# A change to a kernel

A Trainium2 kernel in raw Bass. Each change is traced through the code before it is run; then its result is given, and at the end why.

## The inputs

From the reference program:

~~~python
D_MODEL = 1024
BATCH = 1
SEQ = 512
DEPTH = 1
ATTN_HEADS = 8
HEAD_DIM = 64
ATTN_WIDTH = ATTN_HEADS * HEAD_DIM
IDX_HEADS = 8
IDX_DIM = 64
TOPK_MAX = 256
Q_BLOCK = 128
POOL_WINDOWS = (2, 4, 8, 16)
POOL_GROUPS = len(POOL_WINDOWS)
POOL_WIDTH = D_MODEL - ATTN_WIDTH
POOL_GROUP_DIM = POOL_WIDTH // POOL_GROUPS
REL_BUCKETS = 32
REL_MAX_DIST = 128
N_GROUPS = 4
EXPERTS_PER_GROUP = 8
N_EXPERTS = N_GROUPS * EXPERTS_PER_GROUP
TOP_K_INNER = 2
D_EXPERT = 256
LN_EPS = 1e-5
DEEPNORM_ALPHA = (2 * DEPTH) ** 0.25
DEEPNORM_BETA = (8 * DEPTH) ** -0.25
Q_OFF = 0
K_OFF = Q_OFF + ATTN_WIDTH
V_OFF = K_OFF + ATTN_WIDTH
IQ_OFF = V_OFF + ATTN_WIDTH
IK_OFF = IQ_OFF + IDX_HEADS * IDX_DIM
IW_OFF = IK_OFF + IDX_DIM
P_OFF = IW_OFF + IDX_HEADS
IN_WIDTH = P_OFF + POOL_WIDTH
kernel_name = 'hybrid_dsa_pool_hmoe_deepnorm'
_drawn_inputs = setup_inputs
def setup_inputs(seed: int = 0) -> dict:
    key = jax.random.key(seed)
    ks = jax.random.split(key, 17)
    nrm = lambda k, shape, s: jax.random.normal(k, shape, jnp.float32) * s
    col_scale = jnp.ones((IN_WIDTH,), jnp.float32).at[V_OFF:IQ_OFF].set(DEEPNORM_BETA)
    return {
        'x': nrm(ks[0], (BATCH, SEQ, D_MODEL), 1.0),
        'w_in': nrm(ks[1], (DEPTH, D_MODEL, IN_WIDTH), D_MODEL ** -0.5) * col_scale,
        'w_pool': nrm(ks[2], (DEPTH, POOL_GROUPS, POOL_GROUP_DIM, POOL_GROUP_DIM), POOL_GROUP_DIM ** -0.5),
        'pool_scale': 1.0 + nrm(ks[3], (DEPTH, POOL_WIDTH), 0.05),
        'w_out': nrm(ks[4], (DEPTH, D_MODEL, D_MODEL), D_MODEL ** -0.5) * DEEPNORM_BETA,
        'rel_bias': nrm(ks[5], (REL_BUCKETS, ATTN_HEADS), 0.5),
        'ln1_g': 1.0 + nrm(ks[6], (DEPTH, D_MODEL), 0.05),
        'ln1_b': nrm(ks[7], (DEPTH, D_MODEL), 0.02),
        'w_r1': nrm(ks[8], (DEPTH, D_MODEL, N_GROUPS), D_MODEL ** -0.5),
        'b_r1': nrm(ks[9], (DEPTH, N_GROUPS), 0.01),
        'w_r2': nrm(ks[10], (DEPTH, D_MODEL, N_EXPERTS), D_MODEL ** -0.5),
        'b_r2': nrm(ks[11], (DEPTH, N_EXPERTS), 0.01),
        'w_gate': nrm(ks[12], (DEPTH, N_EXPERTS, D_MODEL, D_EXPERT), D_MODEL ** -0.5),
        'w_up': nrm(ks[13], (DEPTH, N_EXPERTS, D_MODEL, D_EXPERT), D_MODEL ** -0.5),
        'w_down': nrm(ks[14], (DEPTH, N_EXPERTS, D_EXPERT, D_MODEL), D_EXPERT ** -0.5) * DEEPNORM_BETA,
        'ln2_g': 1.0 + nrm(ks[15], (DEPTH, D_MODEL), 0.05),
        'ln2_b': nrm(ks[16], (DEPTH, D_MODEL), 0.02),
    }
def setup_inputs(seed=0):
    import zlib
    import numpy as np
    out = dict(_drawn_inputs(seed))
    spreads = {}
    factors = {'pool_scale': 3.225, 'rel_bias': 2.778, 'b_r1': 29.891, 'b_r2': 8.0, 'ln2_b': 2.861}
    for name, (base, spread) in spreads.items():
        noise = np.random.default_rng([zlib.crc32(name.encode()), seed]).standard_normal(out[name].shape)
        drawn = base * np.exp(spread * noise) if base else spread * noise
        out[name] = __import__('jax').numpy.asarray(drawn.astype(out[name].dtype))
    for name, factor in factors.items():
        out[name] = (out[name] * factor).astype(out[name].dtype)
    return out
~~~

## The kernel

This version passes the check below. Parts that the changes do not touch are left out, as marked.

~~~python
import math
from contextlib import ExitStack
import numpy as np
import concourse.bass as bass
from concourse import mybir
F32 = mybir.dt.float32
F32R = mybir.dt.float32r
BF16 = mybir.dt.bfloat16
U32 = mybir.dt.uint32
I32 = mybir.dt.int32
ALU = mybir.AluOpType
ACT = mybir.ActivationFunctionType
AX = mybir.AxisListType
P = 128
SEQ = 512
D = 1024
NT = SEQ // P
KD = D // P
HEADS = 8
HD = 64
AW = HEADS * HD
NA = AW // P
TOPK = min(256, SEQ // 4)
WINDOWS = (2, 4, 8, 16)
PAD = WINDOWS[-1]
BUCKETS = 32
MAX_DIST = 128
Q_OFF, K_OFF, V_OFF, IQ_OFF = 0, AW, 2 * AW, 3 * AW
IK_OFF = IQ_OFF + AW
IW_OFF = IK_OFF + HD
U_OFF = IW_OFF + HEADS
GROUPS = 4
PER_GROUP = 8
NE = GROUPS * PER_GROUP
DE = 256
ME = DE // P
CAP = 64
SLOTS = 6
PAIRS = NE // 2
LAST = PAIRS - 1
KEPT = 2
STORED = PAIRS - KEPT
PLACE = 4
PAIR_SLOTS = ((2, 3), (1, 0), (4, 5))
EPS = 1e-5
ALPHA = 2.0 ** 0.25
BIG = 1e30
UNUSED = 4096
NONCAUSAL = -1e38
TAKEN = -3e38
TW = SEQ + P
SCALE = HD ** -0.5
def bucket_onehot():
    n = np.maximum(SEQ - 1 - np.arange(TW), 0)
    half = BUCKETS // 2
    nf = np.maximum(n, 1).astype(np.float32)
    large = half + (np.log(nf / np.float32(half)) / np.float32(math.log(MAX_DIST / half)) * np.float32(BUCKETS - half)).astype(np.int32)
    b = np.where(n < half, n, np.minimum(large, BUCKETS - 1))
    return (b[None, :] == np.arange(BUCKETS)[:, None]).astype(np.float32)
def head_counts():
    t = np.arange(PAD) + 1
    return np.stack([w / np.minimum(t, w) for w in WINDOWS]).astype(np.float32)
def layer_kernel(nc, x, w_in, w_pool, pool_scale, w_out, rel_bias, ln1_g, ln1_b, w_r1, b_r1, w_r2, b_r2,
                 w_gate, w_up, w_down, ln2_g, ln2_b, onehot, headfix, out):
    ctx = ExitStack()
    with ctx:
        base = [(nc.sbuf_base + 63) // 64 * 64]
        KB = 1024
        T_LAG, PV_LAG = 4, 6
        LG = 7
        def at(name, offset, shape, dt=F32):
            return nc.alloc_sbuf_tensor_at(name, [P, *shape], dt, offset=base[0] + offset)
        SLOT = 3 * KD * DE * 4
# ... lines 74 to 95 left out
        RB = KD * AW * 4
# ... lines 97 to 112 left out
        OSLOT = 4
# ... lines 114 to 125 left out
        hT = [at(f"hT{i}", o + 4 * KB * i, [KD, P]) for i in range(2)]
# ... lines 127 to 146 left out
        def small(name, shape, dt=F32):
            n = int(np.prod(shape)) * (2 if dt == BF16 else 4)
            t = at(name, cursor[0], shape, dt)
            cursor[0] += (n + 31) // 32 * 32
            return t
        ident = small("ident", [P])
# ... lines 153 to 198 left out
        earlier = small("earlier", [NT + 1, NE])
# ... lines 200 to 213 left out
        bank = [ctx.enter_context(nc.psum_tensor(f"bank{i}", [P, 512], F32)) for i in range(8)]
        y_dram = nc.dram_tensor("y_rows", (2 * SEQ, D), F32, kind="Internal").ap()
        h_dram = nc.dram_tensor("h_rows", (SEQ, D), F32, kind="Internal").ap()
        row_dram = nc.dram_tensor("bias_rows", (P, HEADS, TW), F32, kind="Internal")
        def sem(name):
            return ctx.enter_context(nc.semaphore(name))
# ... lines 220 to 233 left out
        dve_chain = sem("dve_chain")
# ... lines 235 to 268 left out
        pv_ps = sem("pv_ps")
        attn_high = sem("attn_high")
        attn_sb = sem("attn_sb")
        out_ps = sem("out_ps")
        res_ready = sem("res_ready")
        var_ready = sem("var_ready")
        std_ready = sem("std_ready")
        scale_ready = sem("scale_ready")
        norm_ready = sem("norm_ready")
        h_stored = sem("h_stored")
        place_ready = sem("place_ready")
        placeT_ps = sem("placeT_ps")
        placeT_ready = sem("placeT_ready")
        last_ps = sem("last_ps")
        by_weight_ready = sem("by_weight_ready")
        mean_ready = sem("mean_ready")
        std2_ready = sem("std2_ready")
        h_ready = sem("h_ready")
        out_ready = sem("out_ready")
        hT_ps = sem("hT_ps")
        hT_ready = sem("hT_ready")
        hT_ready_dve = sem("hT_ready_dve")
        router_ps = sem("router_ps")
        router_sb = sem("router_sb")
        top_ready = sem("top_ready")
        gate_exp = sem("gate_exp")
        hot_ready = sem("hot_ready")
        earlier_ready = sem("earlier_ready")
        rank_ps = sem("rank_ps")
        hot_tok_ready = sem("hot_tok_ready")
        rank1_ready = sem("rank1_ready")
        at_rank_ready = sem("at_rank_ready")
        list_ps = sem("list_ps")
        list_ready = sem("list_ready")
        row_to_ready = sem("row_to_ready")
        xe_clear = sem("xe_clear")
        zero_ready = sem("zero_ready")
# ... lines 306 to 336 left out
        IQ, U, Q, K, V = range(5)
# ... lines 338 to 341 left out
        LATE = len(tiles) - 2
# ... lines 343 to 352 left out
        NU = len(units)
        def keys(b):
            return P * (b + 1)
        def half_rows(n):
            return slice(CAP * n, CAP * n + CAP)
        def tile_parts(i):
            kind, m = tiles[i]
            if kind == "ik":
                return wik[:, :, :], wt_high[0][:, :, 0:HD + HEADS], wik_low[:, :, :]
            cols = slice(P * m, P * m + P)
            return (ring[ring_of[kind]][:, :, cols], wt_high[i % 2][:, :, :],
                    ring_low[ring_of[kind]][:, :, cols])
        FIRST_SPLIT = 16
        mixes = [8, 10, 12, 14]
        def split_of_wo(u):
            c = u // 2 - FIRST_SPLIT // 2
            return None if u % 2 or not 0 <= c < KD else (c // 2, slice(D // 2 * (c % 2), D // 2 * (c % 2) + D // 2))
        FOUR_BANKS = 10
        def qk_bank(u):
            return u % 4 if u // 2 >= FOUR_BANKS else u % 2
        def pT_of(u):
            return pT[u % 4]
        EARLY_ROUNDS = 14
        FIRST_V = tile_no[(V, 0)]
        pooled_after = [tile_no[(U, 1)], tile_no[(U, 2)], tile_no[(U, 3)], tile_no[(Q, 1)]]
        def half(hh):
            return slice(HD * (hh % 2), HD * (hh % 2) + HD)
        SMALLS = 8 + NA
        LAST_BANKS = ((0, 1), (2, 6), (3, 7), (4, 5))
        block = ctx.enter_context(nc.Block())
        @block.sync
        def _(sp):
# ... lines 385 to 403 left out
            def load_group(g):
                sp.wait_ge(proj_ps, tile_no[(g - 3, NA - 1)] + 1)
                sp.dma_start(ring[ring_of[g]][:, :, :], win[:, :, group_cols[g]:group_cols[g] + AW]).then_inc(group_in[ring_of[g]], 16)
            sp.wait_ge(row_ready, 2)
            sp.dma_start(row_dram.ap().rearrange("c h j -> h c j"), brow[0:HEADS, :].unsqueeze(1).to_broadcast([HEADS, P, TW])).then_inc(row_out, 16)
            load_group(K)
            sp.wait_ge(row_out, 16)
# ... lines 411 to 419 left out
            def load_gate_up(e, j, loaded):
                for s, src in enumerate((w_gate, w_up)):
                    sp.dma_start(wgu[j][:, s, :, :], src[0, bass.ds(e, 1), :, :].rearrange("o (p k) f -> p (o k) f", p=P)).then_inc(loaded, 16)
            def load_down(e, j, loaded):
                sp.dma_start(wd[j][:, :, :], w_down[0, bass.ds(e, 1), :, :].rearrange("o (p m) n -> p (o m) n", p=P)).then_inc(loaded, 16)
            def load_expert(e):
                j = PAIR_SLOTS[e // 2 % 3][e % 2]
                load_gate_up(e, j, gu_in_slot[j])
                load_down(e, j, down_in_slot[j])
            sp.wait_ge(zero_ready, 2)
            sp.dma_start(y_dram.rearrange("(p a) (b n) -> p (a b) n", p=P, n=D // 4),
                         zero[:, :].unsqueeze(1).to_broadcast([P, 2 * SEQ * 4 // P, D // 4])).then_inc(y_zeroed, 16)
            sp.wait_ge(attn_sb, NT)
            def load_x_again(t):
                for i in range(2):
                    sp.dma_start(x_again[t % 2][i][:, :], xv[t][:, D // 2 * i:D // 2 * (i + 1)]).then_inc(x_again_in[t % 2], 16)
            load_x_again(0)
            load_x_again(1)
            for e in (0, 1, 2):
                load_expert(e)
            def store_h(t):
                sp.wait_ge(h_ready, t + 1)
                sp.dma_start(h_dram[P * t:P * t + P, :], h[:, t, :]).then_inc(h_stored, 16)
            for t in range(2):
                sp.wait_ge(res_ready, t + 1)
                load_x_again(t + 2)
                store_h(t)
            sp.wait_ge(out_ps, NT)
            load_expert(3)
            store_h(2)
            load_gate_up(4, PAIR_SLOTS[2][0], gu_in_slot[PAIR_SLOTS[2][0]])
            store_h(3)
            load_down(4, PAIR_SLOTS[2][0], down_in_slot[PAIR_SLOTS[2][0]])
            sp.wait_ge(gathered[0], 16)
            load_expert(5)
            def next_gate_up(p):
                sp.wait_ge(gu_ps, p + 1)
                for n in range(2):
                    j = PAIR_SLOTS[p % 3][n]
                    load_gate_up(2 * (p + 3) + n, j, gu_in_slot[j])
            def next_down(p):
                sp.wait_ge(y_ps, 2 * p + 2)
                for n in range(2):
                    j = PAIR_SLOTS[p % 3][n]
                    load_down(2 * (p + 3) + n, j, down_in_slot[j])
# ... lines 465 to 492 left out
        def _(pool):
            n = [0]
            def link(ins):
                n[0] += 1
                ins.then_inc(pool_chain, 1)
                pool.wait_ge(pool_chain, n[0])
# ... lines 499 to 512 left out
            pool.iota(tok[:, :, :], pattern=[[P, NT], [SEQ, 2]], base=-UNUSED, channel_multiplier=1,
                      allow_small_or_imprecise_dtypes=True).then_inc(consts_ready, 1)
            pool.memset(zero[:, :], 0.0).then_inc(zero_ready, 1)
            pool.memset(eps_t[:, :], EPS / ALPHA ** 2).then_inc(zero_ready, 1)
            def tile_low(i):
                if i < FIRST_V:
                    raw, high, low = tile_parts(i)
                    pool.wait_ge(wt_high_ready, i + 1)
                    pool.tensor_tensor(low, raw, high.bitcast(F32), ALU.subtract).then_inc(wt_low_ready, 1)
# ... lines 522 to 540 left out
            def value_low(c):
                pool.wait_ge(v_high_ready, c + 1)
                pool.tensor_tensor(ring_low[ring_of[V]][:, 2 * c:2 * c + 2, :], ring[ring_of[V]][:, 2 * c:2 * c + 2, :],
                                   v_high[:, 2 * c:2 * c + 2, :].bitcast(F32), ALU.subtract).then_inc(v_low_ready, 1)
# ... lines 545 to 555 left out
            def bias_mask(u):
                b, hh = units[u]
                if b == 0 or hh % 2:
                    return
                pool.wait_ge(keep_ready, b)
                if u < HEADS + 4:
                    pool.wait_ge(relu_used, len(score_no))
                else:
                    pool.wait_ge(logit_ready, u - 3)
                pool.tensor_tensor(bm[u % 4][:, 0:keys(b)], bias8[:, hh, SEQ - keys(b):], keep[b][:, :], ALU.add).then_inc(bm_ready, 1)
            pool.wait_ge(bias_ready, HEADS)
            for u in range(NU):
                b, hh = units[u]
                if u + 3 < NU:
                    bias_mask(u + 3)
                pool.wait_ge(rinv_ready, u + 1)
                p = lg[u % LG][:, 0:keys(b)]
                pool.tensor_scalar(p, p, rinv[:, u % 8:u % 8 + 1], 1.0, ALU.mult, ALU.mult).then_inc(prob_ready, 1)
                if split_of_wo(u) and u % 4:
                    k, cols = split_of_wo(u)
                    pool.wait_ge(wo_high_ready, KD // 2 + u // 2 - FIRST_SPLIT // 2 + 1)
                    pool.tensor_tensor(wo_low[0][:, k, cols], wo[0][:, k, cols], wo_high[k][:, cols].bitcast(F32),
                                       ALU.subtract).then_inc(wo_low_pool, 1)
            pool.wait_ge(ln1_in, 32)
            for t in range(NT):
                pool.wait_ge(norm_ready, t + 1)
                pool.wait_ge(hT_ps, t + 1)
                link(pool.tensor_tensor(h[:, t, :], h[:, t, :], g1[:, :], ALU.mult))
                pool.tensor_tensor(h[:, t, :], h[:, t, :], b1[:, :], ALU.add).then_inc(h_ready, 1)
            pool.wait_ge(out_ps, NT)
            for i in range(2):
                pool.memset(xe[i][:, :], 0.0).then_inc(xe_clear, 1)
            pool.wait_ge(xe_clear, 2)
            pool.wait_ge(list_ready, 1)
            pool.wait_ge(h_stored, 16 * NT)
            def gather(p):
                i = p % 2
                if p >= 2:
                    pool.wait_ge(xeT_ps, 2 * (p - 2) + 2)
                pool.indirect_dma_start(out=xe[i][:, :], out_offset=None, in_=h_dram,
                                        in_offset=bass.IndirectOffsetOnAxis(ap=row_from[:, p:p + 1], axis=0),
                                        bounds_check=SEQ - 1, oob_is_err=False).then_inc(gathered[i], 16)
            def store_y(p):
                pool.wait_ge(y_lo, p + 1)
                pool.wait_ge(y_hi, p + 1)
                pool.indirect_dma_start(out=y_dram, out_offset=bass.IndirectOffsetOnAxis(ap=row_to[:, p:p + 1], axis=0),
                                        in_=ye[p % 2][:, :], in_offset=None,
                                        bounds_check=2 * SEQ - 1, oob_is_err=False).then_inc(y_stored[p % 2], 16)
# ... lines 604 to 612 left out
        def _(act):
            act.dma_start(relb[0:BUCKETS, :], rel_bias).then_inc(onehot_in, 16)
            act.dma_start(hot_c[0:BUCKETS, :], onehot).then_inc(onehot_in, 16)
            def tile_high(i):
                if i < FIRST_V:
                    kind, m = tiles[i]
                    raw, high, low = tile_parts(i)
                    if kind == "ik":
                        act.wait_ge(wik_in, 16)
                    elif m == 0:
                        act.wait_ge(group_in[ring_of[kind]], 16 * (kind // 3 + 1))
                    act.activation(high, raw, ACT.Copy).then_inc(wt_high_ready, 1)
            tile_high(0)
            for g in range(2 * NT):
                act.wait_ge(xT_ps, g + 1)
                k0 = 4 * (g % 2)
                act.activation(xT_high[:, k0:k0 + 4, P * (g // 2):P * (g // 2) + P], bank[g % 2][:, :].rearrange("p (k t) -> p k t", k=4),
                               ACT.Copy).then_inc(xT_high_ready, 1)
            tile_high(1)
            for item in front:
                if item[0] == "tile":
# ... lines 634 to 636 left out
                    if kind == "ik":
                        act.activation(ikT[0:HD, :], bank[2][0:HD, :], ACT.Copy)
                        act.activation(ikT[HD:P, :], bank[2][0:HD, :], ACT.Copy)
                        act.activation(iwT[0:HEADS, :], bank[2][HD:HD + HEADS, :], ACT.Copy).then_inc(proj_sb, 1)
                        tile_high(2)
                        continue
                    dst = {IQ: iqT[:, m, :], Q: qT[:, m, :], K: kT[:, m, :],
                           U: uT[:, m, PAD:], V: v_sb[:, m, :]}[kind]
                    act.activation(dst, bank[2 + i % 2][:, :], ACT.Copy).then_inc(proj_sb, 1)
                    tile_high(i + 2)
                    if kind == K and m < 2:
                        act.wait_ge(group_in[ring_of[V]], 32)
                        for c in (2 * m, 2 * m + 1):
                            act.activation(v_high[:, 2 * c:2 * c + 2, :], ring[ring_of[V]][:, 2 * c:2 * c + 2, :], ACT.Copy).then_inc(v_high_ready, 1)
                elif item[0] == "score":
                    _, b, j = item
# ... lines 653 to 657 left out
            for u in range(NU + PV_LAG):
                if 0 <= u - T_LAG < NU:
# ... lines 660 to 662 left out
                    if w >= 4:
                        act.wait_ge(pv_ps, w - w % 2 - 2)
                    act.activation(pT_of(w)[:, 0:keys(b)], bank[4 + w % 2][:, 0:keys(b)], ACT.Copy).then_inc(pT_ready, 1)
                if u < NU:
                    b, hh = units[u]
# ... lines 668 to 673 left out
                if u >= PV_LAG and units[u - PV_LAG][1] == HEADS - 1:
                    b = units[u - PV_LAG][0]
                    act.wait_ge(pv_ps, u - PV_LAG + 1)
                    act.activation(mix_high[:, 0:NA, P * b:P * b + P], bank[6 + b % 2][:, :].rearrange("p (m t) -> p m t", m=NA),
                                   ACT.Copy).then_inc(attn_high, 1)
                if u in (4, 8):
                    i = LATE + u // 4 - 1
                    act.wait_ge(proj_ps, i + 1)
                    act.activation(v_sb[:, tiles[i][1], :], bank[2 + i % 2][:, :], ACT.Copy).then_inc(proj_sb, 1)
                if u - 1 in mixes:
                    g = mixes.index(u - 1)
                    act.wait_ge(mixed_ps, g + 1)
                    act.activation(mix_high[:, NA + g, :], bank[3 - g % 2][:, :], ACT.Copy, scale=pscale[:, g:g + 1]).then_inc(mixed_high, 1)
                if u in (1, 3, 9, 11):
                    k = KD // 2 + (1, 3, 9, 11).index(u)
                    if u == 1:
                        act.wait_ge(wo_in[1], 16)
                        act.wait_ge(row_out, 16)
                    act.activation(wo_high[k][:, :], wo[1][:, k - KD // 2, :], ACT.Copy).then_inc(wo_high_ready, 1)
                if split_of_wo(u):
                    k, cols = split_of_wo(u)
                    act.wait_ge(wo_in[0], 16)
                    act.activation(wo_high[k][:, cols], wo[0][:, k, cols], ACT.Copy).then_inc(wo_high_ready, 1)
            def normalise(t, k, rows):
                act.wait_ge(var_ready, k + 1)
                act.activation(std[:, :], var_e[:, :], ACT.Sqrt).then_inc(std_ready, 1)
                act.wait_ge(scale_ready, k + 1)
                act.activation(rows, rows, ACT.Identity, bias=nmr[:, 0:1], scale=rstd[:, 0:1]).then_inc(norm_ready, 1)
            def transposed_h(t):
                act.wait_ge(hT_ps, t + 1)
                if t >= 2:
                    act.wait_ge(router_ps, t - 1)
                for k in range(KD // 2):
                    ins = act.activation(hT[t % 2][:, k, :], bank[4][:, P * k:P * k + P], ACT.Identity,
                                         bias=bT[:, k:k + 1], scale=gT[:, k:k + 1])
                ins.then_inc(hT_ready, 1)
# ... lines 710 to 714 left out
            def rows_out(p):
                i = p % 2
                act.wait_ge(xeT_ps, 2 * p + 1)
                if p >= 2:
                    act.wait_ge(gu_ps, p - 1)
                act.activation(xeT[i][:, 0:4, :], bank[0][:, :].rearrange("p (k t) -> p k t", k=4), ACT.Copy).then_inc(xeT_act, 1)
            def silu(p):
                i = p % 2
                act.wait_ge(gu_ps, p + 1)
                if p >= 2:
                    act.wait_ge(act_ready, p - 1)
                act.activation(sil[i][:, :], bank[2 + i][:, 0:DE], ACT.Silu).then_inc(silu_ready, 1)
            def act_out(p):
                i = p % 2
                act.wait_ge(actT_ps, p + 1)
                if p >= 2:
                    act.wait_ge(y_ps, 2 * (p - 2) + 2)
                act.activation(actT[i][:, :, :], bank[6 + i][:, 0:ME * P].rearrange("p (m t) -> p m t", m=ME), ACT.Copy).then_inc(actT_ready, 1)
            def y_out(p):
                act.wait_ge(y_ps, 2 * p + 2)
                if p >= 2:
                    act.wait_ge(y_stored[p % 2], 16 * (p // 2))
                act.activation(ye[p % 2][:, 512:], bank[5][:, :], ACT.Copy).then_inc(y_hi, 1)
            for t in range(NT):
                act.wait_ge(top_ready, t + 1)
                act.activation(ex[:, t, :], gl[:, t, 0:GROUPS], ACT.Exp, bias=neg[:, t, 0:1], accum_out=zs[:, t, 0:1])
                act.activation(zs[:, t, 1:2], em8[:, t, 1:2], ACT.Exp, bias=neg[:, t, 1:2]).then_inc(gate_exp, 1)
            act.activation(probe[:, :], ones[:, 0:1], ACT.Silu)
            act.wait_ge(h_stored, 16 * NT)
            act.wait_ge(hT_ps, NT)
            rows_out(0)
            silu(0)
            rows_out(1)
            act_out(0)
            for p in range(LAST - 1):
                rows_out(p + 2)
                silu(p + 1)
                y_out(p)
                act_out(p + 1)
                if 0 <= p - PLACE < KEPT:
                    act.wait_ge(placeT_ps, p - PLACE + 1)
                    act.activation(placeT[:, p - PLACE, :, :], bank[6 + p % 2][:, :].rearrange("p (t s) -> p t s", t=NT), ACT.Copy).then_inc(placeT_ready, 1)
            y_out(LAST - 1)
            act.wait_ge(count_ready, 1)
            with act.If(act.value_load(mosti[0:1, 0:1], min_val=0, max_val=SEQ) > CAP):
                for t in range(NT):
                    for k in range(2):
                        act.wait_ge(o_rowsT_ps, 2 * t + k + 1)
                        act.activation(o_rowsT[:, 4 * k:4 * k + 4, P * t:P * t + P], bank[k][:, :].rearrange("p (k t) -> p k t", k=4),
                                       ACT.Copy).then_inc(o_rowsT_ready, 1)
                with act.Fori(0, NE) as e:
                    act.wait_ge(o_gu_ps, e + 1)
# ... lines 767 to 779 left out
        def _(dve):
            n = [0]
            def link(ins):
                n[0] += 1
                ins.then_inc(dve_chain, 1)
                dve.wait_ge(dve_chain, n[0])
# ... lines 786 to 790 left out
            dve.wait_ge(row_ps, 1)
            for i, bk in enumerate((4, 7)):
                dve.tensor_scalar(brow[0:HEADS, TW // 2 * i:TW // 2 * (i + 1)], bank[bk][0:HEADS, 0:TW // 2], 1.0 / SCALE, None,
                                  ALU.mult).then_inc(row_ready, 1)
# ... lines 795 to 797 left out
            def topk_round(b):
                s_b = score[:, 0:keys(b)]
                link(dve.max(m8[:, :], s_b))
                link(dve.match_replace(out=s_b, in_to_replace=m8[:, :], in_values=s_b, imm_value=TAKEN))
            def mark_kept(b):
                link(dve.tensor_scalar(keep[b][:, :], score[:, 0:keys(b)], TAKEN / 2, -BIG, ALU.is_gt, ALU.mult))
                dve.sem_inc(keep_ready, 1)
# ... lines 805 to 822 left out
            def wo_second_half_low(k):
                dve.wait_ge(wo_high_ready, k - KD // 2 + 1)
                dve.tensor_tensor(wo_low[1][:, k - KD // 2, :], wo[1][:, k - KD // 2, :], wo_high[k][:, :].bitcast(F32),
                                  ALU.subtract).then_inc(wo_low_dve, 1)
# ... lines 827 to 872 left out
            def statistics(k, rows):
                for i in range(2):
                    link(dve.bn_stats(stats[:, i, :], rows[:, 512 * i:512 * i + 512]))
                link(dve.bn_aggr(mv[:, :], stats[:, :, :]))
                dve.tensor_scalar(var_e[:, :], mv[:, 1:2], EPS, None, ALU.add).then_inc(var_ready, 1)
            def factors(k):
                if k >= 1:
                    dve.wait_ge(norm_ready, k)
                dve.wait_ge(std_ready, k + 1)
                link(dve.reciprocal(rstd[:, :], std[:, :]))
                dve.tensor_scalar(nmr[:, :], mv[:, 0:1], rstd[:, 0:1], -1.0, ALU.mult, ALU.mult).then_inc(scale_ready, 1)
            def transposed_h(t):
                dve.wait_ge(hT_ps, t + 1)
                if t >= 2:
                    dve.wait_ge(router_ps, t - 1)
                for k in range(KD // 2, KD):
                    ins = dve.tensor_scalar(hT[t % 2][:, k, :], bank[5][:, P * (k - KD // 2):P * (k - KD // 2) + P],
                                            gT[:, k:k + 1], bT[:, k:k + 1], ALU.mult, ALU.add)
                ins.then_inc(hT_ready_dve, 1)
            def route(t):
                dve.wait_ge(router_ps, t + 1)
                ps = bank[6 + t % 2][:, 0:GROUPS + NE]
                link(dve.tensor_tensor(gl[:, t, 0:GROUPS], ps[:, 0:GROUPS], br[:, 0:GROUPS], ALU.add))
                dve.tensor_tensor(lf[:, :], ps[:, GROUPS:], br[:, GROUPS:], ALU.add).then_inc(router_sb, 1)
                dve.wait_ge(router_sb, t + 1)
                link(dve.max(gm8[:, :], gl[:, t, :]))
                link(dve.max_index(gi8[:, :], gm8[:, :], gl[:, t, :]))
                link(dve.tensor_copy(gidx[:, :], gi8[:, 0:1]))
                link(dve.tensor_scalar(pen[:, :], gid[:, :, :].rearrange("p g e -> p (g e)"), gidx[:, 0:1], -BIG, ALU.not_equal, ALU.mult))
                link(dve.tensor_tensor(lf[:, :], lf[:, :], pen[:, :], ALU.add))
                link(dve.max(em8[:, t, :], lf[:, :]))
                link(dve.max_index(ei8[:, :], em8[:, t, :], lf[:, :]))
                link(dve.tensor_copy(eidx[:, t, :], ei8[:, 0:2]))
                link(dve.tensor_tensor(hot[:, t, :, :], iota_e[:, :].unsqueeze(1).to_broadcast([P, 2, NE]),
                                       eidx[:, t, :].unsqueeze(2).to_broadcast([P, 2, NE]), ALU.is_equal))
                link(dve.tensor_tensor(hsum[:, t, :], hot[:, t, 0, :], hot[:, t, 1, :], ALU.add))
                dve.sem_inc(hot_ready, 1)
                dve.tensor_tensor(earlier[:, t + 1, :], hsum[:, t, :], earlier[:, t, :], ALU.add).then_inc(earlier_ready, 1)
                dve.wait_ge(earlier_ready, t + 1)
                dve.tensor_tensor(hot_tok[:, t, :, :], hot[:, t, :, :], tok[:, t, :].unsqueeze(2).to_broadcast([P, 2, NE]),
                                  ALU.mult).then_inc(hot_tok_ready, 1)
                link(dve.tensor_scalar(neg[:, t, 0:1], gm8[:, 0:1], -1.0, None, ALU.mult))
                link(dve.tensor_scalar(neg[:, t, 1:2], em8[:, t, 0:1], -1.0, None, ALU.mult))
                dve.sem_inc(top_ready, 1)
            dve.wait_ge(small_in, 16 * SMALLS)
            dve.wait_ge(consts_ready, 2)
            for t in range(NT):
# ... lines 920 to 923 left out
                for i in range(2):
                    hv = h[:, t, 512 * i:512 * i + 512]
                    link(dve.scalar_tensor_tensor(out=hv, in0=x_again[t % 2][i][:, :], scalar=ALPHA, in1=bank[(2 if t % 2 == 0 else 0) + i][:, :],
                                                  op0=ALU.mult, op1=ALU.add))
                dve.sem_inc(res_ready, 1)
                statistics(t, h[:, t, :])
                factors(t)
                if t >= 1:
                    route(t - 1)
            def place(t0, t1, ps):
                ranks_ps = ps.rearrange("p (t e) -> p t e", e=NE)
                for c in range(2):
                    ins = dve.scalar_tensor_tensor(out=hot_rank[:, t0:t1, c, :], in0=ranks_ps, scalar=1.0, in1=hot[:, t0:t1, c, :],
                                                   op0=ALU.add, op1=ALU.mult)
                link(ins)
                link(dve.tensor_reduce(out=rk[:, t0:t1, :], in_=hot_rank[:, t0:t1, :, :], axis=AX.X, op=ALU.add))
                for t in range(t0, t1):
                    ins = dve.tensor_tensor(at_rank[:, t, :, :], iota_r[:, :].unsqueeze(1).to_broadcast([P, 2, CAP]),
                                            rk[:, t, :].unsqueeze(2).to_broadcast([P, 2, CAP]), ALU.is_equal)
                link(ins)
                dve.sem_inc(at_rank_ready, 1)
                dve.tensor_tensor(rank1[:, t0:t1, :], hot_rank[:, t0:t1, 0, :], hot_rank[:, t0:t1, 1, :], ALU.add).then_inc(rank1_ready, 1)
            transposed_h(NT - 1)
            dve.wait_ge(rank_ps, 1)
            place(0, NT - 1, bank[3][:, 0:NE * (NT - 1)])
            route(NT - 1)
            dve.wait_ge(rank_ps, 2)
            place(NT - 1, NT, bank[0][:, 0:NE])
            dve.wait_ge(list_ps, 1)
            link(dve.tensor_scalar(lstf[:, :], bank[2][:, 0:PAIRS], float(UNUSED), None, ALU.add))
            link(dve.tensor_scalar(lsth[:, :], lstf[:, :], float(SEQ), -float(SEQ), ALU.is_ge, ALU.mult))
            dve.tensor_tensor(row_from[:, :], lstf[:, :], lsth[:, :], ALU.add).then_inc(list_ready, 1)
            dve.tensor_copy(row_to[:, :], lstf[:, :]).then_inc(row_to_ready, 1)
            def gated(p):
                i = p % 2
                dve.wait_ge(silu_ready, p + 1)
                if p >= 2:
                    dve.wait_ge(actT_ps, p - 1)
                dve.tensor_tensor(act_row[i][:, :], bank[2 + i][:, DE:2 * DE], sil[i][:, :], ALU.mult).then_inc(act_ready, 1)
            def y_out(p):
                dve.wait_ge(y_ps, 2 * p + 1)
                if p >= 2:
                    dve.wait_ge(y_stored[p % 2], 16 * (p // 2))
                dve.tensor_copy(ye[p % 2][:, 0:512], bank[4][:, :]).then_inc(y_lo, 1)
            def rows_out(p):
                i = p % 2
                dve.wait_ge(xeT_ps, 2 * p + 2)
                if p >= 2:
                    dve.wait_ge(gu_ps, p - 1)
                dve.tensor_copy(xeT[i][:, 4:8, :], bank[1][:, :].rearrange("p (k t) -> p k t", k=4)).then_inc(xeT_dve, 1)
# ... lines 974 to 981 left out
            for c in range(2):
                link(dve.tensor_tensor(last_rank[:, c, :, :], hot[:, :, c, 2 * STORED:NE], rk[:, :, c:c + 1].to_broadcast([P, NT, 2 * KEPT]), ALU.mult))
                link(dve.tensor_tensor(last_wt[:, c, :, :], hot[:, :, c, 2 * STORED:NE], wt[:, :, c:c + 1].to_broadcast([P, NT, 2 * KEPT]), ALU.mult))
            link(dve.tensor_tensor(last_rank[:, 0, :, :], last_rank[:, 0, :, :], last_rank[:, 1, :, :], ALU.add))
            link(dve.tensor_tensor(last_wt[:, 0, :, :], last_wt[:, 0, :, :], last_wt[:, 1, :, :], ALU.add))
# ... lines 987 to 989 left out
            for p in range(LAST - 1):
# ... lines 991 to 999 left out
                if p == PLACE + KEPT:
                    dve.wait_ge(placeT_ps, KEPT)
                    for c in range(2):
                        ins = dve.tensor_scalar(by_weight[:, c, :], ident[:, :], wt[:, NT - 1, c:c + 1], None, ALU.mult)
                    ins.then_inc(by_weight_ready, 1)
                rows_out(p + 2)
# ... lines 1006 to 1037 left out
            def add_stored(t):
                dve.wait_ge(y_gathered[t], 32)
                for c in range(2):
                    link(dve.scalar_tensor_tensor(out=h[:, t, :], in0=yg[t][c][:, :], scalar=wt[:, t, c:c + 1], in1=h[:, t, :],
                                                  op0=ALU.mult, op1=ALU.add))
            def add_last(t):
                for c in range(2):
                    dve.wait_ge(last_ps, 2 * t + c + 1)
                    hv = h[:, t, 512 * c:512 * c + 512]
                    link(dve.tensor_tensor_reduce(out=hv, in0=bank[LAST_BANKS[t][c]][:, :], in1=hv, scale=1.0, scalar=0.0,
                                                  op0=ALU.add, op1=ALU.add, accum_out=row_sum[:, t, c:c + 1]))
                link(dve.tensor_scalar(neg_mean[:, t:t + 1], row_sum[:, t, 0:1], row_sum[:, t, 1:2], -1.0 / D, ALU.add, ALU.mult))
                dve.sem_inc(mean_ready, 1)
                link(dve.scalar_tensor_tensor(out=yg[t][0][:, :], in0=h[:, t, :], scalar=neg_mean[:, t:t + 1], in1=g2[:, :],
                                              op0=ALU.add, op1=ALU.mult))
            def finish(t):
                dve.wait_ge(std2_ready, t + 1)
                link(dve.reciprocal(rstd2[:, t:t + 1], std2[:, t:t + 1]))
                dve.scalar_tensor_tensor(out=yg[t][1][:, :], in0=yg[t][0][:, :], scalar=rstd2[:, t:t + 1], in1=b2[:, :],
                                         op0=ALU.mult, op1=ALU.add).then_inc(out_ready, 1)
# ... lines 1058 to 1069 left out
        def _(pe):
# ... lines 1071 to 1085 left out
            def score_pair(b, j):
                s = score_no[(b, j)]
                if s == 0:
                    pe.wait_ge(proj_sb, 5)
                    pe.wait_ge(row_ready, 2)
                if s >= 4:
                    pe.wait_ge(relu_ready, s - 2)
                for n in range(2):
                    pe.matmul(bank[4 + (s + n) % 4][:, 0:keys(b)], iqT[half(n), j // 2, P * b:P * b + P], ikT[half(n), 0:keys(b)],
                              start=True, stop=True).then_inc(dots_ps, 1)
            pending = []
            for item in front:
# ... lines 1098 to 1133 left out
            def v_passes(i, piece):
                m = tiles[i][1]
                for s_k in range(6 * piece, 6 * piece + 6):
                    s, k = divmod(s_k, KD)
                    lhsT = (xT_high, xT_low, xT_high)[s][:, k, P * m:P * m + P]
                    rhs = (v_high[:, k, :], v_high[:, k, :], ring_low[ring_of[V]][:, k, :])[s]
                    ins = pe.matmul(bank[2 + i % 2][:, :], lhsT, rhs, start=s_k == 0, stop=s_k == 3 * KD - 1)
                if piece == 3:
                    ins.then_inc(proj_ps, 1)
            def mix_channels(g):
                if g < 2:
                    pe.wait_ge(proj_sb, LATE + g + 1)
                else:
                    pe.wait_ge(mixed_sb, g - 1)
                if g == 0:
                    pe.wait_ge(small_in, 16 * SMALLS)
                pe.wait_ge(pooled_ready, g + 1)
                pe.matmul(bank[3 - g % 2][:, :], wpool[:, g, :], uT[:, g, PAD:], start=True, stop=True).then_inc(mixed_ps, 1)
            pe.wait_ge(relu_ready, len(score_no))
            pe.wait_ge(proj_sb, LATE)
            def logits(q):
                b, h0 = units[2 * q]
                if q == FOUR_BANKS + 1:
                    pe.wait_ge(mixed_sb, NA)
                elif q > FOUR_BANKS:
                    pe.wait_ge(logit_ready, 2 * q - 2)
                elif q:
                    pe.wait_ge(logit_ready, 2 * q)
                for n in range(2):
                    pe.matmul(bank[qk_bank(2 * q + n)][:, 0:keys(b)], qT[half(n), h0 // 2, P * b:P * b + P], kT[half(n), h0 // 2, 0:keys(b)],
                              start=True, stop=True).then_inc(qk_ps, 1)
            def transpose_probs(q):
                for w in (2 * q, 2 * q + 1):
                    b = units[w][0]
                    pe.wait_ge(prob_ready, w + 1)
                    if w >= 2:
                        pe.wait_ge(pT_ready, w - 1)
                    for k in range(b + 1):
                        ins = pe.transpose(bank[4 + w % 2][:, P * k:P * k + P], lg[w % LG][:, P * k:P * k + P], ident[:, :])
                    ins.then_inc(pT_ps, 1)
            def weigh_values(q):
                b, h0 = units[2 * q]
                pe.wait_ge(pT_ready, 2 * q + 2)
                if h0 == 0 and b >= 2:
                    pe.wait_ge(attn_sb, b - 1)
                for k in range(b + 1):
                    for n in range(2):
                        ins = pe.matmul(bank[6 + b % 2][half(n), P * (h0 // 2):P * (h0 // 2) + P], v_sb[:, k, HD * (h0 + n):HD * (h0 + n) + HD],
                                        pT_of(2 * q + n)[:, P * k:P * k + P], start=k == 0, stop=k == b)
                        if k == b:
                            ins.then_inc(pv_ps, 1)
# ... lines 1185 to 1200 left out
            def transpose_h(t):
                pe.wait_ge(norm_ready, t + 1)
                if t >= 1:
                    pe.wait_ge(hT_ready, t)
                    pe.wait_ge(hT_ready_dve, t)
                for k in range(KD):
                    ins = pe.transpose(bank[4 + k // 4][:, P * (k % 4):P * (k % 4) + P], h[:, t, P * k:P * k + P], ident[:, :])
                ins.then_inc(hT_ps, 1)
            def router(t):
                pe.wait_ge(hT_ready, t + 1)
                pe.wait_ge(hT_ready_dve, t + 1)
                if t >= 2:
                    pe.wait_ge(router_sb, t - 1)
                for k in range(KD):
                    ins = pe.matmul(bank[6 + t % 2][:, 0:GROUPS + NE], hT[t % 2][:, k, :], wr[:, k, :], start=k == 0, stop=k == KD - 1)
                ins.then_inc(router_ps, 1)
            for t in range(NT):
                if t >= 2:
                    pe.wait_ge(res_ready, t - 1)
                for i in range(2):
                    for k in range(KD):
# ... lines 1222 to 1224 left out
                        if t >= 1 and (i, k) == (1, 3):
                            transpose_h(t - 1)
                        for s, (lhsT, rhs) in enumerate(parts):
                            ins = pe.matmul(bank[(2 if t % 2 == 0 else 0) + i][:, :], lhsT, rhs, start=(k, s) == (0, 0), stop=(k, s) == (KD - 1, 2))
                ins.then_inc(out_ps, 1)
                if t >= 1:
                    router(t - 1)
            def ranks(t0, t1, out):
                pe.wait_ge(hot_ready, t1)
                pe.matmul(out, tri[:, :], hsum[:, t0:t1, :], start=True, stop=False)
                return pe.matmul(out, ones[:, :], earlier[:, t0:t1, :], start=False, stop=True)
            def lists(t0, t1):
                for t in range(t0, t1):
                    for c in range(2):
                        for n in range(2):
                            ins = pe.matmul(bank[2][half_rows(n), 0:PAIRS], at_rank[:, t, c, :], hot_tok[:, t, c, :].rearrange("s (p n) -> s n p", n=2)[:, n, :],
                                            start=(t, c) == (0, 0), stop=(t, c) == (NT - 1, 1))
                return ins
            transpose_h(NT - 1)
            pe.wait_ge(res_ready, NT)
            pe.wait_ge(earlier_ready, NT - 1)
            ranks(0, NT - 1, bank[3][:, 0:NE * (NT - 1)]).then_inc(rank_ps, 1)
            router(NT - 1)
            pe.wait_ge(hot_tok_ready, NT - 1)
            pe.wait_ge(at_rank_ready, 1)
            lists(0, NT - 1)
            ranks(NT - 1, NT, bank[0][:, 0:NE]).then_inc(rank_ps, 1)
            pe.wait_ge(earlier_ready, NT)
            pe.matmul(bank[3][:, 0:NE], ones[:, :], earlier[:, NT, :], start=True, stop=True).then_inc(count_ps, 1)
            pe.wait_ge(hot_tok_ready, NT)
            pe.wait_ge(at_rank_ready, 2)
            lists(NT - 1, NT).then_inc(list_ps, 1)
            def rows(p):
                i = p % 2
                pe.wait_ge(gathered[i], 16 * (p // 2) + 16)
                if p:
                    pe.wait_ge(xeT_act, p)
                    pe.wait_ge(xeT_dve, p)
                xv = xe[i][:, :].rearrange("t (p k) -> t k p", k=KD)
                for k in range(KD):
                    ins = pe.transpose(bank[k // 4][:, P * (k % 4):P * (k % 4) + P], xv[:, k, :], ident[:, :])
                    if k % 4 == 3:
                        ins.then_inc(xeT_ps, 1)
            def gate_up(p):
                i = p % 2
                slots = PAIR_SLOTS[p % 3]
                pe.wait_ge(xeT_act, p + 1)
                pe.wait_ge(xeT_dve, p + 1)
                for j in slots:
                    pe.wait_ge(gu_in_slot[j], 32 * (p // 3) + 32)
                for k in range(KD):
                    for n in range(2):
                        ins = pe.matmul(bank[2 + i][half_rows(n), :], xeT[i][:, k, half_rows(n)], wgu[slots[n]][:, :, k, :], start=k == 0, stop=k == KD - 1)
                ins.then_inc(gu_ps, 1)
            def transpose_act(p):
                i = p % 2
                pe.wait_ge(act_ready, p + 1)
                if p >= 2:
                    pe.wait_ge(actT_ready, p - 1)
                av = act_row[i][:, :].rearrange("t (p m) -> t m p", m=ME)
                for m in range(ME):
                    ins = pe.transpose(bank[6 + i][:, P * m:P * m + P], av[:, m, :], ident[:, :])
                ins.then_inc(actT_ps, 1)
            def down(p):
# ... lines 1289 to 1304 left out
            for p in range(LAST - 1):
# ... lines 1306 to 1308 left out
                if 0 <= p - PLACE < KEPT:
                    pe.wait_ge(place_ready, p - PLACE + 1)
                    for t in range(NT):
                        ins = pe.transpose(bank[6 + p % 2][:, P * t:P * t + P], place_w[:, t, :, :].rearrange("p n s -> p (n s)"), ident[:, :])
                    ins.then_inc(placeT_ps, 1)
                if 0 <= p - PLACE - 1 < KEPT:
# ... lines 1315 to 1351 left out
            def place_rows(t, p):
                for c in range(2):
                    pe.wait_ge((y_lo, y_hi)[c], p + 1)
                    ins = pe.matmul(bank[LAST_BANKS[t][c]][:, :], placeT[:, p - STORED, t, :], ye[p % 2][:, 512 * c:512 * c + 512],
                                    start=p == STORED and t < NT - 1, stop=p == LAST)
                    if p == LAST:
                        ins.then_inc(last_ps, 1)
            def stored_rows(t):
                pe.wait_ge(y_gathered[t], 32)
                pe.wait_ge(by_weight_ready, 1)
                for i in range(2):
                    for c in range(2):
                        pe.matmul(bank[LAST_BANKS[t][i]][:, :], by_weight[:, c, :], yg[t][c][:, 512 * i:512 * i + 512], start=c == 0, stop=False)
# ... lines 1365 to 1380 left out
_INS = ['x', 'w_in', 'w_pool', 'pool_scale', 'w_out', 'rel_bias', 'ln1_g', 'ln1_b', 'w_r1', 'b_r1', 'w_r2', 'b_r2',
        'w_gate', 'w_up', 'w_down', 'ln2_g', 'ln2_b']
def kernel(**inputs):
# ... lines 1384 to 1392 left out
    for name, a in given.items():
        a = _np.ascontiguousarray(a)
        arrays[f"in_{name}_dram"] = a
        args.append(nc.dram_tensor(f"in_{name}_dram", a.shape, _mybir.dt.from_np(a.dtype), kind="ExternalInput").ap())
    args.append(nc.dram_tensor("out_0_dram", (1, SEQ, D), _mybir.dt.float32, kind="ExternalOutput").ap())
# ... lines 1398 to 1401 left out
~~~

## The check

Each version is built for the chip and then run in the instruction-level simulator with its race detector on. The run must end, and the outputs must be finite and agree with the reference within bounds. A version can fail by a data race, a semaphore race, a deadlock, NaN or inf, wrong values, a read of memory that it has not written, or a refusal by the build. The simulator fills memory that was never written with NaN and refuses most reads of bytes that still belong to an earlier tile. The race detector takes semaphore waits and drains, with what follows from them, as order. Queue order serves between TensorE's matmuls and transposes, except in the row-tile case below; on another engine it does not order a compute instruction's write after an earlier compute instruction's read, whatever the distance. It also counts as data races, when nothing orders them, two engines on one PSUM bank and 32-partition quadrant, reads included; two matmuls from different row tiles of one tiling mode into one bank and quadrant; and two Pool instructions in which different Q7 cores both read or both write the same 16 partitions, the cores being counted from each operand's start partition. A wait on an engine's compute instruction covers its earlier compute instructions. Most reads of SBUF or PSUM bytes last written under another tensor's name are refused, padding included.

## Change 1, to the kernel above

~~~diff
--- before.py
+++ after.py
@@ -284,6 +284,8 @@
         mean_ready = sem("mean_ready")
         std2_ready = sem("std2_ready")
         h_ready = sem("h_ready")
+        last_h_ps = sem("last_h_ps")
+        last_h_ready = sem("last_h_ready")
         out_ready = sem("out_ready")
         hT_ps = sem("hT_ps")
         hT_ready = sem("hT_ready")
@@ -438,7 +440,10 @@
             for e in (0, 1, 2):
                 load_expert(e)
             def store_h(t):
-                sp.wait_ge(h_ready, t + 1)
+                if t < NT - 1:
+                    sp.wait_ge(h_ready, t + 1)
+                else:
+                    sp.wait_ge(last_h_ready, 2)
                 sp.dma_start(h_dram[P * t:P * t + P, :], h[:, t, :]).then_inc(h_stored, 16)
             for t in range(2):
                 sp.wait_ge(res_ready, t + 1)
@@ -577,7 +582,7 @@
                     pool.tensor_tensor(wo_low[0][:, k, cols], wo[0][:, k, cols], wo_high[k][:, cols].bitcast(F32),
                                        ALU.subtract).then_inc(wo_low_pool, 1)
             pool.wait_ge(ln1_in, 32)
-            for t in range(NT):
+            for t in range(NT - 1):
                 pool.wait_ge(norm_ready, t + 1)
                 pool.wait_ge(hT_ps, t + 1)
                 link(pool.tensor_tensor(h[:, t, :], h[:, t, :], g1[:, :], ALU.mult))
@@ -736,6 +741,10 @@
                     act.wait_ge(y_stored[p % 2], 16 * (p // 2))
                 act.activation(ye[p % 2][:, 512:], bank[5][:, :], ACT.Copy).then_inc(y_hi, 1)
             for t in range(NT):
+                if t == NT - 1:
+                    for i in range(2):
+                        act.wait_ge(last_h_ps, i + 1)
+                        act.activation(h[:, t, 512 * i:512 * i + 512], bank[i][:, :], ACT.Copy).then_inc(last_h_ready, 1)
                 act.wait_ge(top_ready, t + 1)
                 act.activation(ex[:, t, :], gl[:, t, 0:GROUPS], ACT.Exp, bias=neg[:, t, 0:1], accum_out=zs[:, t, 0:1])
                 act.activation(zs[:, t, 1:2], em8[:, t, 1:2], ACT.Exp, bias=neg[:, t, 1:2]).then_inc(gate_exp, 1)
@@ -948,7 +957,7 @@
             place(0, NT - 1, bank[3][:, 0:NE * (NT - 1)])
             route(NT - 1)
             dve.wait_ge(rank_ps, 2)
-            place(NT - 1, NT, bank[0][:, 0:NE])
+            place(NT - 1, NT, bank[4][:, 0:NE])
             dve.wait_ge(list_ps, 1)
             link(dve.tensor_scalar(lstf[:, :], bank[2][:, 0:PAIRS], float(UNUSED), None, ALU.add))
             link(dve.tensor_scalar(lsth[:, :], lstf[:, :], float(SEQ), -float(SEQ), ALU.is_ge, ALU.mult))
@@ -1240,20 +1249,37 @@
                             ins = pe.matmul(bank[2][half_rows(n), 0:PAIRS], at_rank[:, t, c, :], hot_tok[:, t, c, :].rearrange("s (p n) -> s n p", n=2)[:, n, :],
                                             start=(t, c) == (0, 0), stop=(t, c) == (NT - 1, 1))
                 return ins
+            def busy(times, bk=2):
+                for i in range(times):
+                    pe.matmul(bank[bk][:, 2 * P:4 * P].rearrange("p (c t) -> p c t", c=2), ident[:, :],
+                              ident[:, :].unsqueeze(1).to_broadcast([P, 2, P]), start=True, stop=True)
+            def last_h():
+                for k in range(KD):
+                    ins = pe.transpose(bank[k // 4][:, P * (k % 4):P * (k % 4) + P], hT[(NT - 1) % 2][:, k, :], ident[:, :])
+                    if k % 4 == 3:
+                        ins.then_inc(last_h_ps, 1)
+            pe.wait_ge(res_ready, NT - 1)
+            busy(8)
             transpose_h(NT - 1)
             pe.wait_ge(res_ready, NT)
             pe.wait_ge(earlier_ready, NT - 1)
             ranks(0, NT - 1, bank[3][:, 0:NE * (NT - 1)]).then_inc(rank_ps, 1)
+            busy(3)
             router(NT - 1)
+            last_h()
             pe.wait_ge(hot_tok_ready, NT - 1)
             pe.wait_ge(at_rank_ready, 1)
             lists(0, NT - 1)
-            ranks(NT - 1, NT, bank[0][:, 0:NE]).then_inc(rank_ps, 1)
+            busy(2, 3)
+            ranks(NT - 1, NT, bank[4][:, 0:NE]).then_inc(rank_ps, 1)
+            busy(2, 3)
             pe.wait_ge(earlier_ready, NT)
             pe.matmul(bank[3][:, 0:NE], ones[:, :], earlier[:, NT, :], start=True, stop=True).then_inc(count_ps, 1)
             pe.wait_ge(hot_tok_ready, NT)
             pe.wait_ge(at_rank_ready, 2)
             lists(NT - 1, NT).then_inc(list_ps, 1)
+            pe.wait_ge(last_h_ready, 2)
+            busy(10, 1)
             def rows(p):
                 i = p % 2
                 pe.wait_ge(gathered[i], 16 * (p // 2) + 16)
~~~

### Trace

1. Hunks, in order.
 - New semaphores `last_h_ps` and `last_h_ready`.
 - SP: `store_h(3)` waits `last_h_ready` 2 instead of `h_ready` 4.
 - Pool: the scale-and-shift loop over `h` covers t = 0..2.
 - ACT: before `top_ready` 4 it copies banks 0 and 1 into the two halves of `h[:, 3, :]`.
 - DVE: `place(3, 4)` reads bank 4 instead of bank 0.
 - PE: adds `busy` (columns 256:512 of bank 2, 3 or 1) and `last_h` (transposes of `hT[1]` into banks 0 and 1), moves the last ranks to bank 4, and adds waits on `res_ready` 3 and `last_h_ready` 2.

2. Does `last_h` form the value Pool used to form? Pool computed `h * g1 + b1` on the normalised row. `hT[1][:, k, :]` holds the transposed block k of the same row, scaled by `gT[:, k]` and shifted by `bT[:, k]`: ACT does k = 0..3, DVE k = 4..7. Transposing block k back gives tokens by features 128k..128k+127 at bank k // 4, column 128(k % 4). Bank 0 holds features 0..511 and bank 1 holds 512..1023, matching `h[:, t, 512 * i:512 * i + 512]`. `hT` has the F32 default of `at`, as do `ident` and the banks. Only the rounding of a multiply and add may differ slightly.

3. Is `hT[1]` complete when read? `router(3)` comes just before, with `pe.wait_ge(hT_ready, t + 1)` and `pe.wait_ge(hT_ready_dve, t + 1)` at 4, so both writers have finished. No later `transposed_h` overwrites it.

4. Could an overlay of `hT[1]` be written during the longer lifetime? Its layout neighbours are left out. SP's `load_expert(3)` and `load_gate_up(4)` could already run before `router(3)` read `hT[1]`, so they cannot share it in passing code. `load_down(4)` and everything behind it now follows `last_h_ready` 2, hence the `last_h` reads. `place(0, 3)` was likewise unordered with `router(3)`. `place(3, 4)` needs `rank_ps` 2, posted after `last_h`, and `xeT` follows `xeT_ps`. `route(3)` starts at `router_ps` 4 and may overlap `last_h`, but route(0..2) wrote mostly the same scratch earlier, and its per-t slices lie in tensors such as `gl` and `hot` that were already live. No overlap appears in what is printed.

5. Banks 0 and 1 before `last_h`: output tile 3 uses them and DVE reads them in the residual. `pe.wait_ge(res_ready, NT)` precedes `last_h`, so those reads are over. ACT reads bank 0 after `last_h_ps` 1 while PE writes bank 1, then reads bank 1 after count 2. PE next touches banks 2, 3 and 4, and touches bank 1 only after `pe.wait_ge(last_h_ready, 2)`. Both ACT reads are then complete, which covers `busy(10, 1)` and `rows(0)`.

6. First `busy(8)`: bank 2 held output tile 2. DVE posts `res_ready` 3 after reading banks 2 and 3, and PE waits for NT - 1 = 3. DVE may then read banks 0 and 1 for tile 3, or bank 6 for tile 2. None is bank 2.

7. Does `start=True` of `busy` damage an open group? The Trainium skill's PSUM page says such a matmul clears the written bits of the whole bank in the quadrants it covers. `busy(3)` on bank 2 precedes `lists(0, 3)`, whose group opens at (t, c) = (0, 0). That group stays open until `lists(3, 4)`. Between them the fillers go to bank 3, and the ranks to bank 4. Bank 2's bits survive and the list sum is intact.

8. Bank 3: the first ranks put 96 columns there and DVE reads them in `place(0, 3)`. `busy(2, 3)` comes after `at_rank_ready` 1, which DVE posts after the linked `hot_rank` reads. The second filler finds no reader. The count matmul opens its own group in columns 0:32, and no filler hits bank 3 afterwards.

9. Bank 4: ACT reads it in `transposed_h(3)`; `router(3)` has waited `hT_ready` 4 before the ranks write. DVE reads it after `rank_ps` 2 and posts `at_rank_ready` 2, which PE awaits before `lists(3, 4)`. A printed later user, DVE's `y_out`, takes bank 4 after `y_ps`, so the expert write comes later on PE. Two matmuls form the rank sum, start then stop, with nothing between.

10. Writes to `h[:, 3, :]`: `last_h_ps` covers PE's earlier `transpose_h(3)` read. DVE's statistics finished before `var_ready` 4, which ACT awaited in `normalise`. ACT's own old write is ordered through `norm_ready` 4, PE and `last_h_ps`. Pool no longer touches the row. SP stores after count 2, both halves. DVE's later additions in `add_last` come behind `y_gathered`, whose loads sit behind Pool's `h_stored` 64 wait; PE itself waited for count 2.

11. Waits that left with Pool's last trip: `norm_ready` 4 and `hT_ps` 4. The xe memset now runs after `out_ps` 4 alone. Does `xe` share bytes with `x_again[1]`, still read by DVE after `out_ps` 4, or with `hT[0]`, read by `router(2)`? The address lines of `xe` and `x_again` are left out. The explicit `pool.wait_ge(out_ps, NT)` names the output matmuls as the condition for the memset, which suggests operands of those matmuls underneath. No printed line puts `xe` over the other two.

12. Does anyone still await `h_ready` 4? Its printed waiter is `store_h`, and t = 2 needs 3, which Pool supplies. The left-out lines cannot be checked.

13. Cycle check. ACT reaches its t = 3 trip after `top_ready` 3, from `route(2)`, which needs `router_ps` 3. `last_h` needs `hT_ready` 4, issued before ACT's gate loop by the printed order of helpers. PE's wait for `last_h_ready` 2 needs only `last_h_ps` 2. SP then brings `h_stored` to 64, with all four stores required. Each new semaphore has one incrementing engine, and no smaller count is ambiguous. No cycle forms.

14. Operand legality: the filler's output is [128, 2, 128] at 256 fp32 columns in one bank, with a stride-0 broadcast on the moving side of equal shape; the start partition is 0. ACT reads PSUM and writes SBUF, which is allowed. `ident` was written long before and used by earlier transposes.

15. Forecast: no fault follows from the printed lines. The riskiest new access is ACT's read of banks 0 and 1 against the filler and `rows(0)`, closed by `pe.wait_ge(last_h_ready, 2)`. The remaining doubt is the earlier `xe` memset. A pass is expected.

Verdict before the run: it passes the check (chance of passing: 80 in 100).

### Result

The version passed the check.

## Why change 1 passed

A near version failed with a data race:

~~~text
PsumBankConflict: PSUM bank conflict (core 0): PE WRITE(bank7) and the earlier DVE READ(bank7) both use PSUM bank 7, partitions 0-31, and nothing orders them: the earlier instruction is DVE instruction #366 and engine PE is only synchronized with DVE instructions through #363.
Prior Instruction I-2332 : DVE TensorTensor wait:S[dve_chain]>=182 out=[dt.float32@lf_189_set:[[32, 128], [1, 32]]] in=[dt.float32@bank7_set+4:[[512, 128], [1, 32]], dt.float32@br_173_set+4:[[36, 128], [1, 32]]] op=AluOpType.add  update:S[router_sb]++1
[cut]
~~~

From that version to this one:

~~~diff
--- before.py
+++ after.py
@@ -1250,7 +1250,7 @@
                                             start=(t, c) == (0, 0), stop=(t, c) == (NT - 1, 1))
                 return ins
-            def busy(times):
+            def busy(times, bk=2):
                 for i in range(times):
-                    pe.matmul(bank[7][:, 2 * P:4 * P].rearrange("p (c t) -> p c t", c=2), ident[:, :],
+                    pe.matmul(bank[bk][:, 2 * P:4 * P].rearrange("p (c t) -> p c t", c=2), ident[:, :],
                               ident[:, :].unsqueeze(1).to_broadcast([P, 2, P]), start=True, stop=True)
             def last_h():
@@ -1259,4 +1259,5 @@
                     if k % 4 == 3:
                         ins.then_inc(last_h_ps, 1)
+            pe.wait_ge(res_ready, NT - 1)
             busy(8)
             transpose_h(NT - 1)
@@ -1270,7 +1271,7 @@
             pe.wait_ge(at_rank_ready, 1)
             lists(0, NT - 1)
-            busy(2)
+            busy(2, 3)
             ranks(NT - 1, NT, bank[4][:, 0:NE]).then_inc(rank_ps, 1)
-            busy(2)
+            busy(2, 3)
             pe.wait_ge(earlier_ready, NT)
             pe.matmul(bank[3][:, 0:NE], ones[:, :], earlier[:, NT, :], start=True, stop=True).then_inc(count_ps, 1)
@@ -1278,10 +1279,9 @@
             pe.wait_ge(at_rank_ready, 2)
             lists(NT - 1, NT).then_inc(list_ps, 1)
-            busy(10)
+            pe.wait_ge(last_h_ready, 2)
+            busy(10, 1)
             def rows(p):
                 i = p % 2
                 pe.wait_ge(gathered[i], 16 * (p // 2) + 16)
-                if p == 0:
-                    pe.wait_ge(last_h_ready, 2)
                 if p:
                     pe.wait_ge(xeT_act, p)
~~~

The easiest place to break is the filler between `lists(0, NT - 1)` and the last `ranks`. There PE has waited for `at_rank_ready` 1, while DVE, having posted it, goes on to `rank1` and then `route(NT - 1)`. That route reads `bank[6 + t % 2]`, bank 7 for t = 3.

The near version's filler wrote bank 7. Its message names the `lf` add, which updates `router_sb`, as DVE #366, with PE ordered only through #363. The gap fits `rank1`, the `gl` add and the `lf` add following the signal, so the pair is likely `route(3)` against the first `busy(2)`.

In this version `busy(2, 3)` writes bank 3. Its DVE reads, in `place(0, NT - 1, ...)`, are linked before `dve.sem_inc(at_rank_ready, 1)`. The group in bank 2 stays untouched.

The other retargeted fillers also hold. Bank 2 was read by tile 2's residual, before `res_ready` 3. The last filler writes bank 1 behind `pe.wait_ge(last_h_ready, 2)`, after ACT's copies.

The deciding rule, from the check and the message, is that two engines on one bank and quadrant need an order. The Trainium skill's PSUM page agrees and describes a collision error on the chip, reads included.

The trace in hindsight. The forecast was right. Step 8 decided it: the filler in bank 3 follows `at_rank_ready` 1, behind the reads of `place(0, 3)`. Steps 5, 6 and 7 closed banks 1 and 2. Step 13 rested on a guess, "by the printed order of helpers", since the calls of ACT's `transposed_h` are left out. Steps 4, 11 and 12 also depended on left-out address lines or waiters. The pass settles in the simulator, for the paths that ran, the doubts about the `xe` memset, the lifetime of `hT[1]` and any waiter on `h_ready` 4. It settles none of them for a chip.

To carry over. When filler matmuls are added to a PE queue, list for each one which engine may still read the chosen bank at that point, including what that engine runs just after the last signal PE awaited. Check too that no accumulation group is open in that bank.
